# A change to a kernel

A Trainium2 kernel in Tile for eight cores. Each change is traced through the code before it is run; then its result is given, and at the end why.

## The inputs

From the reference program:

~~~python
D_MODEL = 1024
BATCH = 1
SEQ = 512
DEPTH = 1
CHUNK = 64
Q_BLOCK = 128
EPS = 1e-6
MLA_HEADS = 8
MLA_NOPE = 64
MLA_ROPE = 32
MLA_V = 64
MLA_Q_RANK = 384
MLA_KV_RANK = 256
ROPE_BASE = 10000.0
MLA_WIDTH = MLA_HEADS * MLA_V
DSA_HEADS = 8
DSA_HEAD_DIM = 64
DSA_WIDTH = DSA_HEADS * DSA_HEAD_DIM
IDX_HEADS = 8
IDX_DIM = 32
TOPK_MAX = 256
REL_BUCKETS = 32
REL_MAX_DIST = 128
IN_SPLITS = (MLA_Q_RANK, MLA_KV_RANK, MLA_ROPE, MLA_WIDTH,
             DSA_WIDTH, DSA_WIDTH, DSA_WIDTH, DSA_WIDTH,
             IDX_HEADS * IDX_DIM, IDX_DIM, IDX_HEADS,
             D_MODEL, D_MODEL)
IN_TOTAL = sum(IN_SPLITS)
kernel_name = 'hybrid_mla_dsa_gated_parallel'
_drawn_inputs = setup_float32
def setup_float32(seed: int = 0) -> dict:
    key = jax.random.key(0)
    ks = jax.random.split(key, 13)
    def dense(k, shape):
        return jax.random.normal(k, shape, jnp.float32) * shape[-2] ** -0.5
    def gain(k, shape):
        return 1.0 + 0.05 * jax.random.normal(k, shape, jnp.float32)
    return {
        'x': jax.random.normal(ks[0], (BATCH, SEQ, D_MODEL), jnp.float32),
        'norm_g': gain(ks[1], (DEPTH, D_MODEL)),
        'w_in': dense(ks[2], (DEPTH, D_MODEL, IN_TOTAL)),
        'g_q_lat': gain(ks[3], (DEPTH, MLA_Q_RANK)),
        'w_uq': dense(ks[4], (DEPTH, MLA_Q_RANK, MLA_HEADS * (MLA_NOPE + MLA_ROPE))),
        'g_kv_lat': gain(ks[5], (DEPTH, MLA_KV_RANK)),
        'w_ukv': dense(ks[6], (DEPTH, MLA_KV_RANK, MLA_HEADS * (MLA_NOPE + MLA_V))),
        'w_o_a': dense(ks[7], (DEPTH, MLA_WIDTH, D_MODEL)),
        'w_o_b': dense(ks[8], (DEPTH, DSA_WIDTH, D_MODEL)),
        'w_out': dense(ks[9], (DEPTH, D_MODEL, D_MODEL)),
        'rel_bias': 0.5 * jax.random.normal(ks[10], (REL_BUCKETS, DSA_HEADS), jnp.float32),
        'final_g': gain(ks[11], (D_MODEL,)),
    }
def setup_float32(seed=0):
    import zlib
    import numpy as np
    out = dict(_drawn_inputs(seed))
    spreads = {}
    factors = {'norm_g': 4.559, 'g_q_lat': 8.0, 'g_kv_lat': 8.0, 'rel_bias': 3.131}
    for name, (base, spread) in spreads.items():
        noise = np.random.default_rng([zlib.crc32(name.encode()), seed]).standard_normal(out[name].shape)
        drawn = base * np.exp(spread * noise) if base else spread * noise
        out[name] = __import__('jax').numpy.asarray(drawn.astype(out[name].dtype))
    for name, factor in factors.items():
        out[name] = (out[name] * factor).astype(out[name].dtype)
    return out
def setup_inputs():
    return {k: jnp.asarray(v).astype(jnp.bfloat16) for k, v in setup_float32(0).items()}
~~~

## The kernel

This version passes the check below.

~~~python
import numpy as np
from concourse import mybir
import concourse.bass as bass
from concourse.libnrt import PhysicalAddress, get_dma_mask_from_physical, logical_to_physical_core_id
FP = mybir.dt.float32
BF = mybir.dt.bfloat16
FH = mybir.dt.float16
ALU = mybir.AluOpType
ACT = mybir.ActivationFunctionType
AX = mybir.AxisListType
GROUPS = [list(range(8))]
NEG = -1e30
def input_shard_spec():
    c8 = ("core_a", "core_b", "hbm")
    return {"x": (None, c8, None), "w_uq": (None, None, c8), "w_ukv": (None, None, c8)}
def _buckets(rel):
    n = np.abs(rel)
    nf = np.maximum(n, 1).astype(np.float32)
    large = 8 + (np.log(nf / np.float32(8)) / np.float32(np.log(128 / 8)) * 8).astype(np.int32)
    large = np.minimum(large, 15)
    return (rel > 0).astype(np.int32) * 16 + np.where(n < 8, n, large)
def _tables():
    import ml_dtypes
    bf = ml_dtypes.bfloat16
    rel = np.arange(1024) - 512
    onehot = np.zeros((32, 1024), np.float32)
    onehot[_buckets(rel), np.arange(1024)] = 1
    eye = np.eye(64, dtype=np.float32)
    c = np.zeros((128, 832), np.float32)
    c[:, 0:128] = np.eye(128)
    c[:, 128:192] = np.concatenate([eye, eye], 0)
    anti = eye[::-1]
    c[0:64, 192:256] = anti
    c[64:128, 256:320] = anti
    c[0:64, 320:448] = np.concatenate([eye, eye], 1)
    c[64:128, 448:576] = np.concatenate([eye, eye], 1)
    c[0:64, 576 + 64:576 + 128] = NEG
    c[:, 704:832] = 1.0
    key = np.arange(512)
    adm = np.zeros((8, 512), np.float32)
    for r in range(8):
        adm[r] = np.where(key < 64 * (r + 1), -key * 1e-35, NEG)
    half = 16
    fr = (np.float32(10000.0) ** (-np.arange(half, dtype=np.float32) / half)).astype(np.float32)
    ang = np.arange(512, dtype=np.float32)[:, None] * fr[None, :]
    cs, sn = np.cos(ang), np.sin(ang)
    kr = np.concatenate([cs, cs, -sn, sn], 1)
    sc = np.float32(96 ** -0.5)
    qr = np.concatenate([np.ones((512, 64), np.float32), cs, cs, -sn, sn], 1).T * sc
    ps = np.concatenate([np.concatenate([eye, eye], 1)] * 2, 0)
    fc = np.concatenate([np.eye(128, dtype=np.float32), ps], 1)
    return dict(onehot=onehot.astype(bf), consts=c.astype(bf), adm=adm, kr=kr.astype(np.float32),
                qr=np.ascontiguousarray(qr).astype(np.float16), fc=fc.astype(np.float32))
def kernel(tc, ins, outs):
    nc = tc.nc
    T = _tables()
    D = {k: nc.inline_tensor(v, name="tab_" + k) for k, v in T.items()}
    x, w, out = ins["x"][0], ins["w_in"][0], outs[0][0]
    from contextlib import ExitStack
    E = mybir.EngineType
    with ExitStack() as es:
        es.enter_context(tc.manual_schedule(engines={E.PE, E.Activation, E.DVE, E.SP}))
        sb = es.enter_context(tc.sbuf_pool(name="sb", bufs=1))
        pp = es.enter_context(tc.psum_pool(name="pp", bufs=4))
        dr = es.enter_context(tc.tile_pool(name="dr", bufs=1, space=bass.MemoryType.DRAM))
        def psum(shape, dt=FP, name="bank", tag="bank"):
            return pp.tile(shape, dt, name=name, tag=tag)
        def st(shape, dt=BF, name=None):
            return sb.tile(shape, dt, name=name)
        def mm(out_, lhsT, rhs, start=True, stop=True, **kw):
            nc.tensor.matmul(out_, lhsT=lhsT, rhs=rhs, start=start, stop=stop, **kw)
        def after(dma, what):
            tc.add_manual_dep(dma.ins, what.ins.name, mybir.DependencyInfo(mybir.DependencyClass.Sync, mybir.DependencyReason.DATA), reason="load order")
        def gather(dst, src, pat, kind, stream, behind=None):
            with tc.collective(replica_groups=GROUPS, shared_outs=[dst], sems=1, stream=stream) as cc:
                (recv,) = cc.sems
                inc = cc.remote_dma_broadcast_einops(dst, src, remote_sem=recv, **{kind: pat})
                trigger = cc.last_trigger
                if behind is not None:
                    after(trigger, behind)
                cc.wait_inc(recv, inc, acquire=[dst])
        xo = st([64, 1024], name="xo")
        cst = st([128, 832], name="cst")
        G = st([8, 128], name="G")
        G2 = st([5, 128], name="G2")
        wi = st([128, 8, 296], name="wi")
        idf = st([64, 64], FP, name="idf")
        psm = st([128, 128], FP, name="psm")
        wl = st([128, 8, 672], name="wl")
        adm = st([128, 256], FP, name="adm")
        oneh = st([32, 1024], name="oneh")
        rb = st([32, 8], name="rb")
        w5 = st([128, 8, 5, 64], name="w5")
        wuq = st([128, 3, 96], name="wuq")
        wukv = st([128, 2, 128], name="wukv")
        wg = st([128, 8, 256], name="wg")
        kr = st([64, 64], FP, name="kr")
        qr = st([128, 512], FH, name="qr")
        woa = st([128, 4, 1024], name="woa")
        wob = st([128, 4, 1024], name="wob")
        wo = st([128, 8, 1024], name="wo")
        fg = st([128, 512], name="fg")
        wr = w.rearrange("(k p) c -> p k c", p=128)
        nc.sync.dma_start(out=xo[:], in_=x[:, :])
        nc.scalar.dma_start(out=G[:], in_=ins["norm_g"][0].rearrange("(k p) -> k p", p=128))
        nc.sync.dma_start(out=cst[:, 0:192], in_=D["consts"][:, 0:192])
        nc.sync.dma_start(out=wi[:, 0:4, :], in_=wr[:, 0:4, 3232:3528])
        nc.sync.dma_start(out=wi[:, 4:8, :], in_=wr[:, 4:8, 3232:3528])
        nc.scalar.dma_start(out=idf[:], in_=D["fc"][0:64, 0:64])
        for c in range(0, 6, 2):
            nc.sync.dma_start(out=wl[:, c:c + 2, :], in_=wr[:, c:c + 2, 0:672])
        pid = nc.partition_id()
        for hf in range(2):
            nc.sync.dma_start(
                out=adm[hf * 64:hf * 64 + 64, :],
                in_=D["adm"][bass.ds(pid, 1), hf * 256:hf * 256 + 256].to_broadcast([64, 256]))
        nc.sync.dma_start(out=kr[:], in_=D["kr"][bass.ds(pid * 64, 64), :])
        nc.sync.dma_start(out=wl[:, 6:8, :], in_=wr[:, 6:8, 0:672])
        IDN = cst[:, 0:128]
        I2 = cst[:, 128:192]
        ANT = cst[:, 192:320]
        SEL = [cst[:, 320:448], cst[:, 448:576]]
        DM = cst[:, 576:704]
        mh = st([128, 1], FP, name="mh")
        nc.vector.memset(mh[:], -0.5)
        wm = st([128, 512], name="wm")
        nc.vector.memset(wm[:], 0.0)
        fin = [st([128, 7, 256], name=f"fin{j}") for j in range(2)]
        for j in range(2):
            nc.vector.memset(fin[j][:], 0.0)
        lm = st([128, 6, 64], FH, name="lm")
        nc.gpsimd.memset(lm[:, 5, :], 0.0)
        M = st([128, 136], FP, name="M")
        nc.gpsimd.memset(M[:, 7:8], 3e38)
        qz = st([128, 2, 8, 64], name="qz")
        nc.gpsimd.memset(qz[:], 0.0)
        def warm(n, tag="bank"):
            p = psum([128, 512], tag=tag)
            for i in range(n):
                mm(p[:], wm[:, 0:128], wm[:], i == 0, i == n - 1)
        def rsqrt(out_, ss, name):
            e = st(list(ss.shape), FP, name=name + "_e")
            nc.gpsimd.tensor_scalar(out=e[:], in0=ss, scalar1=1e-6, scalar2=None, op0=ALU.add)
            nc.gpsimd.tensor_tensor(out=out_, in0=e[:], in1=mh[0:ss.shape[0], :].to_broadcast(list(ss.shape)), op=ALU.pow)
        junk = st([128, 1024], name="junk")
        ss = st([64, 1], FP, name="ss")
        rs = st([64, 1], FP, name="rs")
        warm(6)
        px = psum([128, 8, 64], BF, tag="S")
        for k in range(8):
            nc.tensor.transpose(px[:, k, :], xo[:, k * 128:k * 128 + 128], IDN[0:64, 0:64])
        pg = psum([128, 8], BF, tag="S")
        nc.tensor.transpose(pg[:, 0:8], G[:], IDN[0:8, 0:8])
        warm(4)
        gl = st([128, 8], FP, name="gl")
        prod = st([128, 8, 64], FP, name="prod")
        HL = st([128, 8, 128], name="HL")
        nc.vector.tensor_tensor_reduce(out=junk[0:64, :], in0=xo[:], in1=xo[:], scale=1.0 / 1024, scalar=0.0, op0=ALU.mult, op1=ALU.add, accum_out=ss[:])
        nc.vector.tensor_copy(gl[:], pg[:])
        rsqrt(rs[:], ss[:], "rx")
        for j in range(2):
            c = slice(4 * j, 4 * j + 4)
            nc.vector.tensor_tensor(out=prod[:, c, :], in0=px[:, c, :], in1=gl[:, c].unsqueeze(2).to_broadcast([128, 4, 64]), op=ALU.mult)
        dgx = st([64, 64], name="dgx")
        for j in range(2):
            c = slice(4 * j, 4 * j + 4)
            nc.scalar.activation(HL[:, c, 0:64], prod[:, c, :], ACT.Copy)
            nc.vector.tensor_tensor(out=HL[:, c, 64:128], in0=prod[:, c, :], in1=HL[:, c, 0:64], op=ALU.subtract)
        nc.vector.tensor_scalar(out=dgx[:], in0=IDN[0:64, 0:64], scalar1=rs[:], scalar2=None, op0=ALU.mult)
        p1 = psum([128, 296], tag="S")
        for k in range(8):
            mm(p1[:], HL[:, k, :], wi[:, k, :], k == 0, k == 7)
        ph = psum([128, 8, 64], tag="S")
        for k in range(8):
            mm(ph[:, k, :], xo[:, k * 128:k * 128 + 128], dgx[:])
        f = st([64, 256], FP, name="f")
        lo = st([64, 256], FP, name="lo")
        fk = st([64, 40], FP, name="fk")
        lok = st([64, 40], FP, name="lok")
        nc.scalar.activation(lok[:], p1[64:128, 256:296], ACT.Copy)
        nc.scalar.activation(lo[:, 0:256], p1[64:128, 0:256], ACT.Copy)
        nc.vector.tensor_tensor(out=fk[:], in0=p1[0:64, 256:296], in1=lok[:], op=ALU.add)
        kf = st([64, 4, 32], FP, name="kf")
        nc.vector.tensor_scalar(out=kf[:], in0=fk[:, 0:32].unsqueeze(1).to_broadcast([64, 4, 32]), scalar1=rs[:], scalar2=None, op0=ALU.mult)
        la = st([64, 640], FP, name="la")
        krl = st([64, 32], FP, name="krl")
        krs = st([64, 32], FP, name="krs")
        L0 = psum([128, 384])
        L1 = psum([128, 288])
        def latent(ks):
            for k in ks:
                mm(L1[:], HL[:, k, :], wl[:, k, 384:672], k == 0, k == 7)
                mm(L0[:], HL[:, k, :], wl[:, k, 0:384], k == 0, k == 7)
        latent(range(2))
        pk = psum([128, 64], tag="S")
        mm(pk[:], kf[:].rearrange("p a b -> p (a b)"), idf[:])
        aw = st([64, 8], FP, name="aw")
        nc.vector.tensor_tensor(out=f[:, 0:256], in0=p1[0:64, 0:256], in1=lo[:, 0:256], op=ALU.add)
        nc.vector.scalar_tensor_tensor(out=aw[:], in0=fk[:, 32:40], scalar=-1.0, in1=fk[:, 32:40], op0=ALU.mult, op1=ALU.max)
        km = st([128, 64], FP, name="km")
        km_copy = nc.scalar.activation(km[:], pk[:], ACT.Copy)
        ki = st([128, 8, 64], FP, name="ki")
        gather(ki[:], km[:], "R p f -> S p R f", "repeat", "ki")
        qs = st([64, 8, 32], FP, name="qs")
        nc.vector.tensor_tensor(out=qs[:], in0=f[:, 0:256].rearrange("p (h d) -> p h d", d=32), in1=aw[:].unsqueeze(2).to_broadcast([64, 8, 32]), op=ALU.mult)
        latent(range(2, 4))
        pq = psum([128, 2, 64])
        for hh in range(2):
            mm(pq[:, hh, :], qs[:, 4 * hh:4 * hh + 4, :].rearrange("p a b -> p (a b)"), idf[:])
        hm = st([128, 8, 64], name="hm")
        nc.vector.tensor_tensor(out=hm[:], in0=ph[:], in1=gl[:, 0:8].unsqueeze(2).to_broadcast([128, 8, 64]), op=ALU.mult)
        hT = st([128, 8, 8, 64], name="hT")
        gather(hT[:], hm[:], "R p k f -> S p R k f", "repeat", "h")
        qi = st([128, 2, 64], FP, name="qi")
        nc.scalar.activation(qi[:], pq[:], ACT.Copy)
        sg = st([128, 4], FP, name="sg")
        for hh in range(2):
            nc.vector.tensor_scalar(out=sg[hh * 64:hh * 64 + 64, :], in0=fk[:, 32 + 4 * hh:36 + 4 * hh], scalar1=0.0, scalar2=0.5, op0=ALU.is_ge, op1=ALU.subtract)
        Dw = st([128, 4, 64], FP, name="Dw")
        nc.vector.tensor_tensor(out=Dw[:], in0=I2.unsqueeze(1).to_broadcast([128, 4, 64]), in1=sg[:].unsqueeze(2).to_broadcast([128, 4, 64]), op=ALU.mult)
        d_ = nc.sync.dma_start(out=rb[:], in_=ins["rel_bias"][:, :])
        after(d_, km_copy)
        nc.sync.dma_start(out=oneh[:], in_=D["onehot"][:, :])
        nc.sync.dma_start(out=G2[0:3, :], in_=ins["g_q_lat"][0].rearrange("(k p) -> k p", p=128))
        nc.sync.dma_start(out=G2[3:5, :], in_=ins["g_kv_lat"][0].rearrange("(k p) -> k p", p=128))
        nc.sync.dma_start(out=wuq[:], in_=ins["w_uq"][0].rearrange("(b p) c -> p b c", p=128))
        nc.sync.dma_start(out=wukv[:], in_=ins["w_ukv"][0].rearrange("(b p) c -> p b c", p=128))
        for k in range(0, 8):
            nc.sync.dma_start(out=w5[:, k, :, :], in_=wr[:, k, bass.ds(pid * 64 + 672, 2112)].rearrange("p (a b) -> p a b", b=64)[:, 0:33:8, :])
        nc.sync.dma_start(out=cst[:, 192:704], in_=D["consts"][:, 192:704])
        nc.sync.dma_start(out=qr[:], in_=D["qr"][:, :])
        latent(range(4, 8))
        nc.scalar.activation(la[:, 384:640], L1[64:128, 0:256], ACT.Copy)
        nc.scalar.activation(la[:, 0:384], L0[64:128, :], ACT.Copy)
        nc.scalar.activation(krl[:], L1[64:128, 256:288], ACT.Copy)
        nc.vector.tensor_tensor(out=la[:, 384:640], in0=la[:, 384:640], in1=L1[0:64, 0:256], op=ALU.add)
        nc.vector.tensor_tensor(out=la[:, 0:384], in0=la[:, 0:384], in1=L0[0:64, :], op=ALU.add)
        junk2 = st([64, 256], FP, name="junk2")
        s2 = st([64, 2], FP, name="s2")
        rs2 = st([64, 1], FP, name="rs2")
        nc.gpsimd.tensor_tensor(out=rs2[:], in0=rs[:], in1=rs[:], op=ALU.mult)
        rl = st([128, 4, 512], FP, name="rl")
        for t in range(4):
            p = psum([128, 512], tag="S")
            for hh in range(2):
                nc.tensor.matmul(p[hh * 64:hh * 64 + 64, :], lhsT=qi[32 * t:32 * t + 32, hh, :], rhs=ki[32 * t:32 * t + 32, :, :], start=True, stop=True, tile_position=(32 * t, 64 * hh))
            if t % 2 == 0:
                nc.scalar.activation(rl[:, t, :], p[:], ACT.Relu)
            else:
                nc.vector.tensor_scalar(out=rl[:, t, :], in0=p[:], scalar1=0.0, scalar2=None, op0=ALU.max)
        nc.vector.tensor_tensor(out=krs[:], in0=krl[:], in1=L1[0:64, 256:288], op=ALU.add)
        nc.scalar.activation(junk[0:64, 0:384], la[:, 0:384], ACT.Square, scale=384 ** -0.5, accum_out=s2[:, 0:1])
        nc.vector.tensor_tensor_reduce(out=junk2[:], in0=la[:, 384:640], in1=la[:, 384:640], scale=1.0 / 256, scalar=0.0, op0=ALU.mult, op1=ALU.add, accum_out=s2[:, 1:2])
        k1 = st([64, 32], FP, name="k1")
        k2 = st([64, 32], FP, name="k2")
        kp = st([64, 32], FH, name="kp")
        nc.vector.scalar_tensor_tensor(out=k1[:], in0=krs[:], scalar=rs[:], in1=kr[:, 0:32], op0=ALU.mult, op1=ALU.mult)
        nc.vector.scalar_tensor_tensor(out=k2[:, 0:16], in0=krs[:, 16:32], scalar=rs[:], in1=kr[:, 32:48], op0=ALU.mult, op1=ALU.mult)
        nc.vector.scalar_tensor_tensor(out=k2[:, 16:32], in0=krs[:, 0:16], scalar=rs[:], in1=kr[:, 48:64], op0=ALU.mult, op1=ALU.mult)
        nc.vector.tensor_tensor(out=kp[:], in0=k1[:], in1=k2[:], op=ALU.add)
        warm(1)
        p = psum([128, 256])
        for t in (0, 2, 1, 3):
            for hf in range(2):
                mm(p[hf * 64:hf * 64 + 64, :], Dw[:, t, :], rl[:, t, hf * 256:hf * 256 + 256], t == 0, t == 3)
        s0 = st([128, 256], FP, name="s0")
        nc.vector.tensor_tensor(out=s0[:], in0=p[:], in1=adm[:], op=ALU.add)
        sw = st([128, 256], FP, name="sw")
        rounds = iter(range(16))
        def topk(n, between=()):
            between = list(between)
            for _ in range(n):
                i = next(rounds)
                src = s0 if i == 0 else sw
                m8 = M[:, 8 + 8 * i:16 + 8 * i]
                nc.vector.max(out=m8, in_=src[:])
                if between:
                    between.pop(0)()
                if i < 15:
                    nc.vector.match_replace(out=sw[:], in_to_replace=m8, in_values=src[:], imm_value=-3e38)
                if between:
                    between.pop(0)()
            for b in between:
                b()
        idh = st([128, 128], FH, name="idh")
        nc.gpsimd.tensor_copy(idh[:], IDN)
        id2 = st([128, 64], FH, name="id2")
        nc.gpsimd.tensor_copy(id2[64:96, :].rearrange("p (a b) -> p a b", a=2), IDN[64:96, 64:96].unsqueeze(1).to_broadcast([32, 2, 32]))
        d2 = st([64, 2, 64], FP, name="d2")
        e2 = st([64, 2], FP, name="e2")
        r2 = st([64, 2], FP, name="r2")
        nc.gpsimd.tensor_scalar(out=e2[:], in0=s2[:], scalar1=rs2[:], scalar2=1e-6, op0=ALU.mult, op1=ALU.add)
        nc.gpsimd.tensor_tensor(out=r2[:], in0=e2[:], in1=mh[0:64, :].to_broadcast([64, 2]), op=ALU.pow)
        nc.gpsimd.tensor_tensor(out=r2[:], in0=r2[:], in1=rs[:].to_broadcast([64, 2]), op=ALU.mult)
        mk_d2 = lambda: nc.vector.tensor_tensor(out=d2[:], in0=IDN[0:64, 0:64].unsqueeze(1).to_broadcast([64, 2, 64]), in1=r2[:].unsqueeze(2).to_broadcast([64, 2, 64]), op=ALU.mult)
        topk(1, [mk_d2])
        pg2 = psum([128, 5], BF)
        nc.tensor.transpose(pg2[:], G2[:], IDN[0:5, 0:5])
        gl2 = st([128, 5], FP, name="gl2")
        nc.scalar.activation(gl2[:], pg2[:], ACT.Copy)
        rv = st([8, 1024], name="rv")
        for j in range(2):
            p = psum([8, 512])
            mm(p[:], rb[:], oneh[:, j * 512:j * 512 + 512])
            nc.scalar.activation(rv[:, j * 512:j * 512 + 512], p[:], ACT.Copy)
        rd = dr.tile([8, 1024], BF, name="rd")
        nc.sync.dma_start(out=rd[:], in_=rv[:])
        kvm = st([128, 512], name="kvm")
        qm = st([128, 8, 64], name="qm")
        pqk = psum([128, 512], name="pqk")
        def qk(ks):
            for k in ks:
                mm(pqk[:], w5[:, k, 1:3, :].rearrange("p a b -> p (a b)"), hT[:, :, k, :], k == 0, k == 7)
        qk(range(2))
        p = psum([128, 6, 64], FP)
        for b in range(5):
            mm(p[:, b, :], la[:, b * 128:b * 128 + 128], d2[:, b // 3, :])
        mm(p[64:96, 5, :], kp[:], idh[0:64, 0:64])
        nc.scalar.activation(lm[:, 0:5, :], p[:, 0:5, :], ACT.Copy)
        lm_copy = nc.scalar.activation(lm[64:96, 5, :], p[64:96, 5, :], ACT.Copy)
        for k in range(0, 8, 4):
            d_ = nc.sync.dma_start(out=wg[:, k:k + 4, :], in_=wr[:, k:k + 4, bass.ds(pid * 256 + 3528, 256)])
            if k == 0:
                after(d_, lm_copy)
        lt = st([128, 8, 6, 64], FH, name="lt")
        gather(lt[:], lm[:], "R p b f -> S p R b f", "repeat", "lat")
        qk(range(2, 8))
        for hf in range(2):
            r = slice(hf * 64, hf * 64 + 64)
            nc.scalar.activation(kvm[r, 0:256], pqk[64:128, hf * 256:hf * 256 + 256], ACT.Copy)
        p = psum([128, 4, 64])
        for r in range(8):
            o = (r % 2) * 64
            for k in range(8):
                mm(p[o:o + 64, r // 2, :], hT[:, r, k, :], w5[:, k, 3, :], k == 0, k == 7)
        kv_copy = nc.scalar.activation(kvm[:, 256:512], p[:].rearrange("p a b -> p (a b)"), ACT.Copy)
        kva = st([128, 8, 512], name="kva")
        gather(kva[:], kvm[:], "R p f -> S p R f", "repeat", "kv")
        for hf in range(2):
            r = slice(hf * 64, hf * 64 + 64)
            nc.scalar.activation(qm[r, :, :].rearrange("p a b -> p (a b)"), pqk[0:64, :], ACT.Copy, scale=0.125)
        qa = st([128, 8, 64], name="qa")
        gather(qa[:], qm[:], "R p S f -> S p R f", "rearrange", "q")
        for hf in range(2):
            r = slice(hf * 64, hf * 64 + 64)
            nc.gpsimd.tensor_copy(qz[r, hf, :, :], qa[r, :, :])
        B = st([128, 4, 512], name="B")
        for hh in range(2):
            v = rd[hh:hh + 1, bass.ds(449 - 64 * pid, 575)]
            src = bass.AP(tensor=v.tensor, offset=v.offset, ap=[[1, 64], [2048, 4], [1, 512]])
            d_ = nc.sync.dma_start(out=B[hh * 64:hh * 64 + 64, :, :], in_=src)
            if hh == 0:
                after(d_, kv_copy)
        woar = ins["w_o_a"][0].rearrange("(t p) c -> p t c", p=128)
        wobr = ins["w_o_b"][0].rearrange("(t p) c -> p t c", p=128)
        wor = ins["w_out"][0].rearrange("(k p) c -> p k c", p=128)
        nc.sync.dma_start(out=woa[:, 0:2, :], in_=woar[:, 0:2, :])
        nc.sync.dma_start(out=woa[:, 2:4, :], in_=woar[:, 2:4, :])
        nc.sync.dma_start(out=wob[:, 0:2, :], in_=wobr[:, 0:2, :])
        uq = st([128, 3, 128], FH, name="uq")
        ukv = st([128, 2, 128], FH, name="ukv")
        for b in range(2):
            nc.gpsimd.tensor_scalar(out=ukv[:, b, :], in0=wukv[:, b, :], scalar1=gl2[:, 3 + b:4 + b], scalar2=None, op0=ALU.mult)
        for b in range(3):
            nc.gpsimd.tensor_scalar(out=uq[:, b, 0:96], in0=wuq[:, b, :], scalar1=gl2[:, b:1 + b], scalar2=None, op0=ALU.mult)
        nc.gpsimd.tensor_copy(uq[:, :, 96:112], uq[:, :, 80:96])
        nc.gpsimd.tensor_copy(uq[:, :, 112:128], uq[:, :, 64:80])
        th = st([128, 512], FP, name="th")
        zc = st([128, 512], FP, name="zc")
        zap = st([64, 512], FP, name="zap")
        zb = st([64, 8, 64], name="zb")
        zg = st([128, 8, 2, 64], name="zg")
        v3 = lambda a: a.rearrange("p (r f) -> p r f", f=64)
        pz = psum([128, 512], name="pz")
        def zmm(ks):
            for k in ks:
                for o in range(2):
                    mm(pz[o * 64:o * 64 + 64, :], w5[:, k, 4 * o, :], hT[:, :, k, :], k == 0, k == 7)
        zmm(range(4))
        qT = st([128, 512], FH, name="qT")
        kT = st([128, 512], FH, name="kT")
        pk_ = psum([128, 512])
        mm(pk_[64:128, :], id2[64:96, :], lt[64:96, :, 5, :], True, True, tile_position=(64, 64))
        for b in range(2):
            mm(pk_[0:64, :], ukv[:, b, 0:64], lt[:, :, 3 + b, :], b == 0, b == 1)
        pq_ = psum([128, 512])
        for b in range(3):
            mm(pq_[:], uq[:, b, :], lt[:, :, b, :], b == 0, b == 2)
        nc.scalar.activation(kT[:], pk_[:], ACT.Copy)
        topk(8)
        nc.vector.tensor_tensor(out=qT[:], in0=pq_[:], in1=qr[:], op=ALU.mult)
        zmm(range(4, 8))
        va = st([128, 4, 64], name="va")
        pva = psum([128, 4, 64], name="pva")
        for kb in range(4):
            for i in range(2):
                for b in range(2):
                    mm(pva[i * 64:i * 64 + 64, kb, :], lt[:, 2 * kb + i, 3 + b, :], ukv[:, b, 64:128], b == 0, b == 1)
        def gate_mm(i):
            p = psum([128, 8, 64])
            for k in range(8):
                mm(p[:].rearrange("p a b -> p (a b)"), wg[:, k, i * 128:i * 128 + 128], hT[:, :, k, :], k == 0, k == 7)
            return p
        def gate_act(i, p):
            return nc.scalar.activation(zg[:, :, i, :], p[:], ACT.Tanh, scale=0.5)
        nm = st([128, 4], FP, name="nm")
        sm = st([128, 4], FP, name="sm")
        ri = st([128, 4], FP, name="ri")
        PTm = [st([128, 4, 128], name=f"PTm{qb}") for qb in range(4)]
        dgm = st([128, 4, 128], name="dgm")
        Pm = [st([128, 512], name=f"P{qb}") for qb in range(4)]
        sp = []
        for qb in range(4):
            n = 128 * (qb + 1)
            p = psum([128, 512], tag="S")
            sp.append(p)
            mm(p[:, 0:n], qT[:, qb * 128:qb * 128 + 128], kT[:, 0:n], True, False)
            mm(p[:, qb * 128:n], IDN, DM, False, True)
        pg0 = gate_mm(0)
        def mla_max(qb):
            n = 128 * (qb + 1)
            nc.vector.tensor_reduce(out=nm[:, qb:qb + 1], in_=sp[qb][:, 0:n], axis=AX.X, op=ALU.max, negate=True)
            nc.scalar.activation(Pm[qb][:, 0:n], sp[qb][:, 0:n], ACT.Exp, bias=nm[:, qb:qb + 1], accum_out=sm[:, qb:qb + 1])
        def mla_rec(qb):
            nc.vector.reciprocal(ri[:, qb:qb + 1], sm[:, qb:qb + 1])
        def mla_dg(qb):
            nc.vector.tensor_scalar(out=dgm[:, qb, :], in0=IDN, scalar1=ri[:, qb:qb + 1], scalar2=None, op0=ALU.mult)
        pT = [None] * 4
        def mla_T(qb):
            pT[qb] = psum([128, 4, 128], name=f"pT{qb}")
            for kb in range(qb + 1):
                mm(pT[qb][:, kb, :], Pm[qb][:, kb * 128:kb * 128 + 128], dgm[:, qb, :])
        def mla_TC(qb):
            return nc.scalar.activation(PTm[qb][:, 0:qb + 1, :], pT[qb][:, 0:qb + 1, :], ACT.Copy)
        def mla_pv(qb):
            for kb in range(qb + 1):
                mm(py[0:64, qb * 128:qb * 128 + 128], va[:, kb, :], PTm[qb][:, kb, :], kb == 0, kb == qb)
        pS = [None] * 4
        def dsa_logits(t):
            pS[t] = psum([128, 512], name=f"pS{t}", tag="S")
            mm(pS[t][:], ANT, B[:, t, :], True, False)
            for kh in range(2):
                for hh in range(2):
                    mm(pS[t][hh * 64:hh * 64 + 64, kh * 256:kh * 256 + 256], qz[:, kh, 2 * t + hh, :], kva[:, 2 * t + hh, 0:256], False, False)
        topk(1, [lambda: mla_max(0), lambda: mla_max(1)])
        nc.scalar.activation(va[:], pva[:], ACT.Copy)
        nc.scalar.activation(th[:], pz[:], ACT.Tanh, scale=0.5)
        nc.scalar.activation(zc[:], pz[:], ACT.Copy, scale=0.25)
        topk(1, [lambda: (mla_rec(0), mla_max(2)), lambda: mla_dg(0)])
        mla_T(0)
        mla_TC(0)
        dsa_logits(0)
        topk(1, [lambda: (mla_rec(1), mla_max(3)), lambda: mla_dg(1)])
        mla_T(1)
        gate_act(0, pg0)
        mla_TC(1)
        dsa_logits(1)
        nc.scalar.activation(th[:], th[:], ACT.Copy, bias=1.0)
        nc.gpsimd.tensor_tensor(out=zap[:], in0=th[0:64, :], in1=zc[0:64, :], op=ALU.mult)
        nc.gpsimd.tensor_tensor(out=zb[:], in0=v3(th[64:128, :]), in1=v3(zc[64:128, :]), op=ALU.mult)
        topk(1, [lambda: mla_rec(2), lambda: mla_dg(2)])
        mla_T(2)
        mla_TC(2)
        py = psum([128, 512], name="py")
        mla_pv(0)
        mla_pv(1)
        dsa_logits(2)
        topk(1, [lambda: mla_rec(3), lambda: mla_dg(3)])
        mla_T(3)
        mla_TC(3)
        mla_pv(2)
        dsa_logits(3)
        mla_pv(3)
        zbr = st([64, 8, 64], name="zbr")
        gather(zbr[:], zb[:], "R p S f -> S p R f", "rearrange", "zb")
        zz = st([128, 4, 64], FP, name="zz")
        zv = zbr[:].rearrange("p (t h) f -> p t h f", h=2)
        for h in range(2):
            nc.gpsimd.tensor_copy(zz[h * 64:h * 64 + 64, :, :], zv[:, :, h, :])
        d_ = nc.sync.dma_start(out=wob[:, 2:4, :], in_=wobr[:, 2:4, :])
        topk(2)
        C = st([128, 129], FP, name="C")
        for hf in range(2):
            nc.vector.tensor_scalar(out=C[hf * 64:hf * 64 + 64, :], in0=M[64 - hf * 64:128 - hf * 64, 7:136], scalar1=-5e29, scalar2=None, op0=ALU.max)
        mn = st([128, 129], FP, name="mn")
        nc.vector.tensor_tensor(out=mn[:], in0=M[:, 7:136], in1=C[:, ::-1], op=ALU.min)
        thr = st([128, 1], FP, name="thr")
        nc.vector.tensor_reduce(out=thr[:], in_=mn[:], axis=AX.X, op=ALU.max)
        ma = st([128, 256], name="ma")
        nc.vector.tensor_scalar(out=ma[:], in0=s0[:], scalar1=thr[:], scalar2=NEG, op0=ALU.is_lt, op1=ALU.mult)
        ya = st([64, 8, 64], name="ya")
        ya_op = nc.vector.tensor_tensor(out=ya[:].rearrange("p a b -> p (a b)"), in0=py[0:64, :], in1=zap[:], op=ALU.mult)
        yr = st([64, 8, 64], name="yr")
        gather(yr[:], ya[:], "R p S f -> S p R f", "rearrange", "ya")
        y2 = st([128, 4, 64], name="y2")
        yrv = yr[:].rearrange("p (t h) f -> p t h f", h=2)
        for h in range(2):
            y2_op = nc.gpsimd.tensor_copy(y2[h * 64:h * 64 + 64, :, :], yrv[:, :, h, :])
        for t in range(4):
            for hf in range(2):
                mm(pS[t][:, hf * 256:hf * 256 + 256], SEL[hf], ma[:], False, hf == 1)
        pg1 = gate_mm(1)
        TA = st([128, 4, 2, 64], name="TA")
        def a_half(pA, j):
            for cb in range(4 * j, 4 * j + 4):
                for t in range(4):
                    mm(pA[:, cb, :], woa[:, t, cb * 128:cb * 128 + 128], y2[:, t, :], t == 0, t == 3)
        def a_gate(pA):
            nc.vector.scalar_tensor_tensor(out=TA[:], in0=zr[:, 0:4, :, :], scalar=1.0, in1=pA[:].rearrange("p (a b) f -> p a b f", b=2), op0=ALU.add, op1=ALU.mult)
        def a_out(po, cbs):
            for cb in cbs:
                for hf in range(2):
                    mm(po[hf * 64:hf * 64 + 64, :], TA[:, cb // 2, cb % 2, :], wo[:, cb, hf * 512:hf * 512 + 512], False, False)
        nb = st([128, 4], FP, name="nb")
        sb_ = st([128, 4], FP, name="sb_")
        rb_ = st([128, 4], FP, name="rb_")
        y3 = st([128, 4, 64], name="y3")
        dgb = st([128, 4, 128], name="dgb")
        Pb = [st([128, 512], name=f"Pb{t}") for t in range(4)]
        PTb = [st([128, 4, 128], name=f"PTb{t}") for t in range(4)]
        pv = psum([128, 4, 64], name="pv")
        def smax(t):
            nc.vector.tensor_reduce(out=nb[:, t:t + 1], in_=pS[t][:], axis=AX.X, op=ALU.max, negate=True)
            nc.scalar.activation(Pb[t][:], pS[t][:], ACT.Exp, bias=nb[:, t:t + 1], accum_out=sb_[:, t:t + 1])
        def norm(t):
            p = psum([128, 4, 128])
            for kb in range(4):
                mm(p[:, kb, :], Pb[t][:, kb * 128:kb * 128 + 128], dgb[:, t, :])
            return p
        def pvs(t, p):
            if t == 0:
                nc.vector.tensor_copy(PTb[t][:], p[:])
            else:
                nc.scalar.activation(PTb[t][:], p[:], ACT.Copy)
            for kb in range(4):
                for hh in range(2):
                    r = slice(hh * 64, hh * 64 + 64)
                    mm(pv[r, t, :], kva[:, 2 * t + hh, 256 + kb * 64:320 + kb * 64], PTb[t][:, kb, hh * 64:hh * 64 + 64], kb == 0, kb == 3)
        def gated(t):
            nc.vector.tensor_tensor(out=y3[:, t, :], in0=pv[:, t, :], in1=zz[:, t, :], op=ALU.mult)
        def b_side(t):
            for cb in range(8):
                mm(pB[:, cb, :], wob[:, t, cb * 128:cb * 128 + 128], y3[:, t, :], t == 0 and cb == 0, t == 3 and cb == 7)
        pA = psum([128, 8, 64], name="pA")
        def dg(t):
            nc.vector.reciprocal(rb_[:, t:t + 1], sb_[:, t:t + 1])
            nc.vector.tensor_scalar(out=dgb[:, t, :], in0=IDN, scalar1=rb_[:, t:t + 1], scalar2=None, op0=ALU.mult)
        pA = psum([128, 8, 64], name="pA")
        for t in range(4):
            smax(t)
        last_g = gate_act(1, pg1)
        zr = st([128, 8, 2, 64], name="zr")
        gather(zr[:], zg[:], "R p S a f -> S p R a f", "rearrange", "zg", y2_op)
        for c in range(0, 8, 2):
            d_ = nc.sync.dma_start(out=wo[:, c:c + 2, :], in_=wor[:, c:c + 2, :])
            if c == 0:
                after(d_, ya_op)
            if c == 4:
                after(d_, last_g)
        for hf in range(2):
            nc.sync.dma_start(out=fg[hf * 64:hf * 64 + 64, :], in_=ins["final_g"][hf * 512:hf * 512 + 512].unsqueeze(0).to_broadcast([64, 512]))
        nc.sync.dma_start(out=psm[:], in_=D["fc"][:, 128:256])
        dg(0)
        n0 = norm(0)
        dg(1)
        n1 = norm(1)
        a_half(pA, 0)
        dg(2)
        n2 = norm(2)
        pvs(0, n0)
        pvs(1, n1)
        dg(3)
        n3 = norm(3)
        a_half(pA, 1)
        pvs(2, n2)
        gated(0)
        gated(1)
        po = psum([128, 512], tag="S", name="po")
        for hf in range(2):
            mm(po[hf * 64:hf * 64 + 64, :], IDN[0:64, 0:64], xo[:, hf * 512:hf * 512 + 512], True, False, tile_position=(0, hf * 64))
        pB = psum([128, 8, 64], tag="S", name="pB")
        b_side(0)
        pvs(3, n3)
        b_side(1)
        gated(2)
        gated(3)
        a_gate(pA)
        b_side(2)
        b_side(3)
        a_out(po, range(2))
        mg = st([128, 8, 64], name="mg")
        tav = TA[:].rearrange("p a b f -> p (a b) f")
        def merge(j):
            c = slice(4 * j, 4 * j + 4)
            nc.vector.scalar_tensor_tensor(out=mg[:, c, :].rearrange("p (a b) f -> p a b f", b=2), in0=zr[:, 4 + 2 * j:6 + 2 * j, :, :], scalar=1.0, in1=pB[:, c, :].rearrange("p (a b) f -> p a b f", b=2), op0=ALU.add, op1=ALU.mult)
            c = slice(2 if j == 0 else 4, 4 * j + 4)
            nc.vector.tensor_tensor(out=mg[:, c, :], in0=mg[:, c, :], in1=tav[:, c, :], op=ALU.add)
        merge(0)
        merge(1)
        for cb in range(8):
            for hf in range(2):
                mm(po[hf * 64:hf * 64 + 64, :], mg[:, cb, :], wo[:, cb, hf * 512:hf * 512 + 512], False, cb == 7)
        sf = st([128, 1], FP, name="sf")
        nc.scalar.activation(junk[:, 0:512], po[:], ACT.Square, scale=1.0 / 32, accum_out=sf[:])
        p = psum([128, 1], tag="S")
        mm(p[:], psm[:], sf[:])
        ef = st([128, 1], FP, name="ef")
        nc.vector.tensor_scalar(out=ef[:], in0=p[:], scalar1=1e-6, scalar2=None, op0=ALU.add)
        rf = st([128, 1], FP, name="rf")
        nc.gpsimd.tensor_tensor(out=rf[:], in0=ef[:], in1=mh[:], op=ALU.pow)
        of = [st([128, 256], name=f"of{j}") for j in range(2)]
        for j in range(2):
            c = slice(256 * j, 256 * j + 256)
            nc.vector.scalar_tensor_tensor(out=of[j][:], in0=po[:, c], scalar=rf[:], in1=fg[:, c], op0=ALU.mult, op1=ALU.mult)
        with tc.collective(replica_groups=GROUPS, shared_outs=[fin[0][:], fin[1][:]], sems=2, stream="fin") as cc:
            for arm in tc.SwitchCoreId([E.Pool]):
                rank = arm.logical % 8
                chip = arm.logical - rank
                phys = [logical_to_physical_core_id(chip + r, arm.node_id_4, trn_type="TRN2") for r in range(8)]
                masks = [get_dma_mask_from_physical(q, phys[0]) for q in phys]
                to = PhysicalAddress.from_phys(phys[0], node_id=arm.node_id_4)
                if rank == 0:
                    cc.wait_entry_barrier(synchronizes=[fin[0][:], fin[1][:]])
                    for j in range(2):
                        cc.wait_inc(cc.sems[j], sum(bin(m).count("1") for m in masks[1:]), acquire=[fin[j][:]])
                else:
                    for j in range(2):
                        cc.remote_dma(fin[j][:, rank - 1, :], of[j][:], remote_sem=cc.sems[j], pid=to.pnc, routing_id=to.rid, dma_engine_mask=masks[rank])
        ov = out.rearrange("(r p) (n f) -> n p r f", r=8, n=2)
        for j in range(2):
            nc.scalar.dma_start(out=ov[:, :, 0, 256 * j:256 * j + 256], in_=of[j][:])
        for j in range(2):
            for hf in range(2):
                eng = nc.sync if hf == 0 else nc.scalar
                eng.dma_start(out=ov[hf, :, 1:8, 256 * j:256 * j + 256], in_=fin[j][hf * 64:hf * 64 + 64, :, :])
~~~

## The check

Each version is built for the chip and then run in the instruction-level simulator with its race detector on. The run must end, and the outputs must be finite and agree with the reference within bounds. A version can fail by a data race, a semaphore race, a deadlock, NaN or inf, wrong values, a read of memory that it has not written, or a refusal by the build. The simulator fills memory that was never written with NaN and refuses most reads of bytes that still belong to an earlier tile. Tile gives a tile its slot at its first write; tiles of one tag take their slots in the order in which the code first writes them, while other ready work may be reordered; a deadlock over slots is found when the kernel is built.

## Change 1, to the kernel above

~~~diff
--- before.py
+++ after.py
@@ -39,7 +39,7 @@
     key = np.arange(512)
     adm = np.zeros((8, 512), np.float32)
     for r in range(8):
-        adm[r] = np.where(key < 64 * (r + 1), -key * 1e-35, NEG)
+        adm[r] = np.where(key < 64 * (r + 1), -key * 1e-35, NEG).reshape(256, 2).T.reshape(-1)
     half = 16
     fr = (np.float32(10000.0) ** (-np.arange(half, dtype=np.float32) / half)).astype(np.float32)
     ang = np.arange(512, dtype=np.float32)[:, None] * fr[None, :]
@@ -227,7 +227,7 @@
         nc.sync.dma_start(out=wukv[:], in_=ins["w_ukv"][0].rearrange("(b p) c -> p b c", p=128))
         for k in range(0, 8):
             nc.sync.dma_start(out=w5[:, k, :, :], in_=wr[:, k, bass.ds(pid * 64 + 672, 2112)].rearrange("p (a b) -> p a b", b=64)[:, 0:33:8, :])
-        nc.sync.dma_start(out=cst[:, 192:704], in_=D["consts"][:, 192:704])
+        nc.sync.dma_start(out=cst[:, 192:832], in_=D["consts"][:, 192:832])
         nc.sync.dma_start(out=qr[:], in_=D["qr"][:, :])
         latent(range(4, 8))
         nc.scalar.activation(la[:, 384:640], L1[64:128, 0:256], ACT.Copy)
@@ -262,7 +262,7 @@
         p = psum([128, 256])
         for t in (0, 2, 1, 3):
             for hf in range(2):
-                mm(p[hf * 64:hf * 64 + 64, :], Dw[:, t, :], rl[:, t, hf * 256:hf * 256 + 256], t == 0, t == 3)
+                mm(p[hf * 64:hf * 64 + 64, :], Dw[:, t, :], rl[:, t, hf::2], t == 0, t == 3)
         s0 = st([128, 256], FP, name="s0")
         nc.vector.tensor_tensor(out=s0[:], in0=p[:], in1=adm[:], op=ALU.add)
         sw = st([128, 256], FP, name="sw")
@@ -272,11 +272,13 @@
             for _ in range(n):
                 i = next(rounds)
                 src = s0 if i == 0 else sw
+                if i == 11:
+                    nc.vector.match_replace(out=sw[:], in_to_replace=M[:, 88:96], in_values=sw[:], imm_value=-3e38)
                 m8 = M[:, 8 + 8 * i:16 + 8 * i]
                 nc.vector.max(out=m8, in_=src[:])
                 if between:
                     between.pop(0)()
-                if i < 15:
+                if i != 10 and i < 15:
                     nc.vector.match_replace(out=sw[:], in_to_replace=m8, in_values=src[:], imm_value=-3e38)
                 if between:
                     between.pop(0)()
@@ -450,7 +452,9 @@
         mla_T(0)
         mla_TC(0)
         dsa_logits(0)
-        topk(1, [lambda: (mla_rec(1), mla_max(3)), lambda: mla_dg(1)])
+        mla_rec(1)
+        mla_max(3)
+        mla_dg(1)
         mla_T(1)
         gate_act(0, pg0)
         mla_TC(1)
@@ -458,14 +462,16 @@
         nc.scalar.activation(th[:], th[:], ACT.Copy, bias=1.0)
         nc.gpsimd.tensor_tensor(out=zap[:], in0=th[0:64, :], in1=zc[0:64, :], op=ALU.mult)
         nc.gpsimd.tensor_tensor(out=zb[:], in0=v3(th[64:128, :]), in1=v3(zc[64:128, :]), op=ALU.mult)
-        topk(1, [lambda: mla_rec(2), lambda: mla_dg(2)])
+        mla_rec(2)
+        mla_dg(2)
         mla_T(2)
         mla_TC(2)
         py = psum([128, 512], name="py")
         mla_pv(0)
         mla_pv(1)
         dsa_logits(2)
-        topk(1, [lambda: mla_rec(3), lambda: mla_dg(3)])
+        mla_rec(3)
+        mla_dg(3)
         mla_T(3)
         mla_TC(3)
         mla_pv(2)
@@ -478,15 +484,27 @@
         for h in range(2):
             nc.gpsimd.tensor_copy(zz[h * 64:h * 64 + 64, :, :], zv[:, :, h, :])
         d_ = nc.sync.dma_start(out=wob[:, 2:4, :], in_=wobr[:, 2:4, :])
-        topk(2)
         C = st([128, 129], FP, name="C")
-        for hf in range(2):
-            nc.vector.tensor_scalar(out=C[hf * 64:hf * 64 + 64, :], in0=M[64 - hf * 64:128 - hf * 64, 7:136], scalar1=-5e29, scalar2=None, op0=ALU.max)
         mn = st([128, 129], FP, name="mn")
-        nc.vector.tensor_tensor(out=mn[:], in0=M[:, 7:136], in1=C[:, ::-1], op=ALU.min)
         thr = st([128, 1], FP, name="thr")
-        nc.vector.tensor_reduce(out=thr[:], in_=mn[:], axis=AX.X, op=ALU.max)
+        bad = st([128, 1], name="bad")
+        nbad = st([1, 1], mybir.dt.int32, name="nbad")
         ma = st([128, 256], name="ma")
+        def threshold(a, b):
+            for hf in range(2):
+                nc.vector.tensor_scalar(out=C[hf * 64:hf * 64 + 64, a:b], in0=M[64 - hf * 64:128 - hf * 64, 7 + a:7 + b], scalar1=-5e29, scalar2=None, op0=ALU.max)
+            lo_, hi_ = 128 - (b - 1), 128 - a
+            nc.vector.scalar_tensor_tensor(out=mn[:, a:b], in0=M[:, 7 + lo_:8 + hi_], scalar=-5e29, in1=C[:, a:b][:, ::-1], op0=ALU.max, op1=ALU.min)
+            nc.vector.tensor_reduce(out=thr[:], in_=mn[:, a:b], axis=AX.X, op=ALU.max)
+        threshold(40, 89)
+        nc.vector.tensor_tensor(out=bad[:], in0=M[:, 95:96], in1=thr[:], op=ALU.is_gt)
+        pbad = psum([1, 1], tag="S")
+        mm(pbad[:], bad[:], cst[:, 704:705])
+        nc.vector.tensor_copy(nbad[:], pbad[:])
+        more = nc.values_load(nbad[:], engines=[E.DVE], min_val=0, max_val=128)
+        with tc.If(more > 0):
+            topk(5)
+            threshold(0, 129)
         nc.vector.tensor_scalar(out=ma[:], in0=s0[:], scalar1=thr[:], scalar2=NEG, op0=ALU.is_lt, op1=ALU.mult)
         ya = st([64, 8, 64], name="ya")
         ya_op = nc.vector.tensor_tensor(out=ya[:].rearrange("p a b -> p (a b)"), in0=py[0:64, :], in1=zap[:], op=ALU.mult)
@@ -498,7 +516,7 @@
             y2_op = nc.gpsimd.tensor_copy(y2[h * 64:h * 64 + 64, :, :], yrv[:, :, h, :])
         for t in range(4):
             for hf in range(2):
-                mm(pS[t][:, hf * 256:hf * 256 + 256], SEL[hf], ma[:], False, hf == 1)
+                mm(pS[t][:, hf::2], SEL[hf], ma[:], False, hf == 1)
         pg1 = gate_mm(1)
         TA = st([128, 4, 2, 64], name="TA")
         def a_half(pA, j):
~~~

### Trace

1. The diff, in order.
 - `_tables`: each `adm` row is permuted to even keys then odd keys; shape stays (8, 512).
 - The `cst` load grows to columns 192:832.
 - Score matmul: the moving operand becomes `rl[:, t, hf::2]`, 256 fp32 at step 2; output is PSUM tag "bank".
 - `topk`: round 10 skips its `match_replace`; round 11 does it first, from `M[:, 88:96]`.
 - Three `topk(1, ...)` calls and `topk(2)` go; their lambdas become plain calls.
 - New: `bad`, `nbad`, a `threshold(a, b)` function, `pbad` in PSUM tag "S", a matmul, a copy, `values_load` on DVE, and `tc.If(more > 0)` with `topk(5)` and `threshold(0, 129)`.
 - Mask matmuls write `pS[t][:, hf::2]`.

2. Permutation. `reshape(256, 2).T.reshape(-1)` puts keys 0, 2, ..., 510 in columns 0:256 and 1, 3, ..., 511 in 256:512. The load gives half `hf` columns `hf * 256:hf * 256 + 256`, so partitions 0:64 hold even keys and 64:128 odd keys. The scores use `rl[:, t, hf::2]`, the same split: hf=0 begins 0, 2 and ends at 510; hf=1 ends at 511. `SEL[0]` takes rows 0:64 of `ma` to columns 0, 2, ..., and `SEL[1]` rows 64:128 to 1, 3, .... The three agree. The output of each mask matmul is 256 columns within one 2 KiB bank, so the step costs speed only.

3. `cst` columns 704:832 are written with 1.0 by `c[:, 704:832] = 1.0`, and `cst` is [128, 832]. The widened DMA writes columns up to 832 before `cst[:, 704:705]` is read. Those bytes have a writer.

4. Round count. Unconditional: `topk(1, [mk_d2])` is round 0, `topk(8)` rounds 1 to 8, then two single calls are rounds 9 and 10. That is 11 rounds, filling `M[:, 8:96]`. `topk(5)` is rounds 11 to 15, filling 96:136. Round 10 has m8 = `M[:, 88:96]`; round 11 replaces exactly those before its max. Round 15 does no replace, as before. The iterator is consumed to 16 and no further.

5. Does `threshold(40, 89)` read unwritten columns of `M`? C takes `M[..., 47:96]`. lo_ = 128 - 88 = 40 and hi_ = 88, so the other operand is `M[:, 47:96]`, 49 columns, matching `mn[:, 40:89]`. All lie below 96. Column a+i of `mn` pairs count 40+i with reversed C, count 88-i, which sum to 128. The full form 0:129 reads 7:136, and column 7 was set to 3e38. Nothing unwritten is read. `bad` compares the 88th value `M[:, 95:96]` with `thr` on every row, both halves being separate rows, so a row whose one half needs more than 88 values is flagged by that half.

6. The moved lambdas. `mla_rec(1)`, `mla_max(3)`, `mla_dg(1)` keep their order before `mla_T(1)`; the same holds for 2 and 3. `sm`, `ri`, `dgm` are written before they are read. No wait went with the removed rounds except data on `M` and `sw`, which later code takes from the new calls.

7. Operands of the new instructions. `bad` is bf16 [128, 1], a 0/1 value, fine as lhsT with rhs `cst[:, 704:705]`: output [1, 1] in PSUM, sum at most 128. The copy to `nbad` is DVE from PSUM to int32 in SBUF. `scalar_tensor_tensor` takes M and C from partition 0, the same quadrant. `values_load` reads `nbad` after its writer. Nothing here is refused by a printed rule.

8. PSUM slots of tag "S". `pp = ... psum_pool(name="pp", bufs=4)`, and each tag shares its own four slots; two tags of four fill the eight banks. Holders by first write: `sp[0]` to `sp[3]`, then `dsa_logits(t)` writes `pS[0]` to `pS[3]`, each replacing an `sp` that `mla_max` has finished reading. `dsa_logits(3)` stands before `mla_pv(3)`, so all four are written before `pbad`. Can a slot be free for `mm(pbad[:], bad[:], cst[:, 704:705])`? The next in order is the slot of `pS[0]`.

9. When is `pS[0]` released? Its accesses are `dsa_logits(0)`, then the mask matmuls `mm(pS[t][:, hf::2], SEL[hf], ma[:], False, hf == 1)`, then `smax(0)`, with `nc.vector.tensor_reduce(... in_=pS[t][:] ...)` and the Exp activation. All but the first come later in code than `pbad`. The other three `pS` tiles have the same later readers, so none of the four can be free.

10. Could those later accesses run ahead of `pbad`? The mask matmul needs `ma`, made from `thr`. `thr` is rewritten inside `tc.If(more > 0)`, and `ma` follows the If. `more` comes from `nbad`, copied from `pbad`. The chain is: `pbad` write waits for release of `pS[0]`; that needs `smax(0)`; that needs the mask matmuls; those need `ma`; that needs the If on `more`; that needs `nbad`; that needs `pbad`. It closes on itself by data alone. PE and DVE also sit in `manual_schedule`, so their program order gives the same answer. Before the change the first "S" tile after `pS` was `po`, allocated after the `smax` loop, so no such cycle existed.

11. Would the "bank" tag or a ninth bank relieve it? `pbad` carries `tag="S"` explicitly, and the two tags already take 8 banks of 2 KiB. The [1, 1] shape does not shrink it, since PSUM tiles are padded to a bank. The Trainium skill's PSUM page also gives only 8 banks per partition.

12. Weighing. Permutation, counts, threshold windows and the ones column close as correct. The fault in steps 8 to 10 is independent of data and schedule: five live tiles on four "S" slots, with the fifth needed before any of the four can be freed. The forecast is a slot deadlock, found at build.

Verdict before the run: it deadlocks (chance of passing: 3 in 100).

### Result

The version deadlocked.

~~~text
concourse.bass_interp.DeadlockException: Deadlock detected!
Tile bank_702 (needed by I-703, InstMatmult from kernel.py::71) is waiting for a slot of tag 'S' of pool 'pp' (bufs=4); all of that tag's slots are held by pS0_619, pS1_634, pS2_654, pS3_671.
If the tiles on a line above must be live at the same time, raise bufs= for their tag or give some of them another tag.
Core 0, ins I-704, InstTensorCopy from kernel.py::503 deadlocked waiting for instruction I-703, InstMatmult from kernel.py::71 to complete in instruction I-704
Core 0, ins I-706, InstTensorLoad from kernel.py::504 deadlocked waiting for instruction I-704, InstTensorCopy from kernel.py::503 to complete in instruction I-706
Core 0, ins I-709, InstRegisterAlu from kernel.py::504 deadlocked waiting for instruction I-706, InstTensorLoad from kernel.py::504 to start in instruction I-709
Core 0, ins I-711, InstRegisterAlu from kernel.py::504 deadlocked waiting for instruction I-706, InstTensorLoad from kernel.py::504 to start in instruction I-711
Core 0, ins I-715, BassTileConditionalBlock from kernel.py::505 deadlocked waiting for instr
~~~

## Trying a fix

Steps 8 to 10 found this fault. The message's bank_702 is `pbad`, needed by matmul I-703. Its four holders are pS0_619, pS1_634, pS2_654 and pS3_671; I-704 is the copy to `nbad`. `pbad` needs a slot outside tag 'S', so it moves to "bank".

~~~diff
--- before.py
+++ after.py
@@ -499,5 +499,5 @@
         threshold(40, 89)
         nc.vector.tensor_tensor(out=bad[:], in0=M[:, 95:96], in1=thr[:], op=ALU.is_gt)
-        pbad = psum([1, 1], tag="S")
+        pbad = psum([1, 1])
         mm(pbad[:], bad[:], cst[:, 704:705])
         nc.vector.tensor_copy(nbad[:], pbad[:])
~~~

At `pbad`, tag "bank" has one long holder, `py`, read by `ya_op` after the If. The readers of `pva`, `pg0` and all four `pT` tiles need nothing from `nbad`, so a slot frees. `pbad` ends at its copy, before `pg1`, and the bank total stays eight. The remaining risk is the register load and the conditional block on DVE, which the deadlock kept from running to the end. Chance of passing: 80 in 100.

The patched version passed the check.

The run confirms that `pbad` on tag "bank" breaks the cycle and that the patched version passes; it was not run on a chip. The patch cures the fault and keeps the whole change. By the code, moving `dsa_logits(3)` behind the If would also leave `pbad` a slot, the one of `sp[3]`; this is untested.

## Why change 1 failed

The rule that decides the case is the language's: tiles of one tag share its `bufs` slots, and a slot comes free only after the last access to its tile. What protected these lines before the change was code order: the next "S" tile after the four `pS` was `po`, written after every `smax`, and nothing that `ma` needed went through PSUM tag "S" behind them.

On a chip. The build stops while the instructions are being ordered, so no program exists and nothing reaches a chip.

The trace in hindsight. The forecast before the first run was right, by the real cause: steps 8 to 10 decided it.

In step 10 the sentence "PE and DVE also sit in `manual_schedule`, so their program order gives the same answer" is unsupported, since no printed rule says what that call fixes; the data chain does not need it.

Step 11 asks whether the "bank" tag would relieve it and answers by bank count, as if it would not. That is wrong: the patched version relieves it through "bank" with the 8 banks unchanged, because a slot of that tag comes free without `ma`.

The patched version's pass supports the closings of steps 2 to 7 in the simulator, except that nothing printed shows whether the body of `tc.If(more > 0)`, with rounds 11 to 15 and `threshold(0, 129)`, was run.

To carry over. When a change adds a PSUM tile whose result gates later work, list the tiles then holding its tag's slots, and check that a slot is free or that at least one of them has no remaining reader or writer that depends on that result or stands, in a fixed order, behind work that does. If all of the tag's slots are held and every holder has such an access, the new tile never gets a slot.
